# A change to a kernel

A Trainium2 kernel in raw Bass for eight cores. Each change is traced through the code before it is run; then its result is given, and at the end why.

## The inputs

From the reference program:

~~~python
D_MODEL = 2048
BATCH = 1
SEQ = 8192
DEPTH = 1
DEC_BATCH = 4
DEC_SEQ = 2048
HEAD_DIM = 128
N_HEADS_A = 8
N_KV_A = 2
N_HEADS_B = 8
D_A = N_HEADS_A * HEAD_DIM
D_KV_A = N_KV_A * HEAD_DIM
D_B = N_HEADS_B * HEAD_DIM
D_MIX = D_A + D_B
D_IN = D_A + 2 * D_KV_A + D_A + 4 * D_B
N_META = 16
GRID_W = 64
WIN_R_MAX = 8
WIN_C = 16
Q_BLOCK = 128
ROPE_THETA = 10000.0
EPS = 1e-6
def setup_inputs(seed: int = 0) -> dict:
    key = jax.random.key(seed)
    ks = jax.random.split(key, 12)
    f32 = jnp.float32
    return {
        "x_prompt": jax.random.normal(ks[0], (BATCH, SEQ, D_MODEL), f32),
        "x_sample": jax.random.normal(ks[1], (DEC_BATCH, DEC_SEQ, D_MODEL), f32),
        "meta_tokens": jax.random.normal(ks[2], (N_META, D_MODEL), f32),
        "norm_w": 1.0 + 0.02 * jax.random.normal(ks[3], (DEPTH, D_MODEL), f32),
        "w_in": jax.random.normal(ks[4], (DEPTH, D_MODEL, D_IN), f32) * D_MODEL ** -0.5,
        "q_norm_a": 1.0 + 0.02 * jax.random.normal(ks[5], (DEPTH, HEAD_DIM), f32),
        "k_norm_a": 1.0 + 0.02 * jax.random.normal(ks[6], (DEPTH, HEAD_DIM), f32),
        "q_norm_b": 1.0 + 0.02 * jax.random.normal(ks[7], (DEPTH, HEAD_DIM), f32),
        "k_norm_b": 1.0 + 0.02 * jax.random.normal(ks[8], (DEPTH, HEAD_DIM), f32),
        "rpb": 0.1 * jax.random.normal(ks[9], (DEPTH, N_HEADS_B, 2 * WIN_R_MAX - 1, 2 * WIN_C - 1), f32),
        "w_out": jax.random.normal(ks[10], (DEPTH, D_MIX, D_MODEL), f32) * D_MIX ** -0.5,
    }
~~~

## The kernel

This version passes the check below. Parts that the changes do not touch are left out, as marked.

~~~python
import contextlib
import numpy as np
import concourse.bass as bass
import concourse.mybir as mybir
from concourse.bass_utils import run_bass_kernel_spmd
F32 = mybir.dt.float32
BF16 = mybir.dt.bfloat16
ACT = mybir.ActivationFunctionType
ALU = mybir.AluOpType
AX = mybir.AxisListType
D = 2048
HD = 128
NEG = -30000.0
EPS = 1e-6
NCORES = 8
META = 12
G_QA, G_ZA, G_QB, G_KB, G_VB, G_ZB, G_OUT = 0, 6, 10, 14, 18, 22, 26
C_KV = 1024
SEQS = (
    {"tag": "p", "slots": 12, "own": 2, "nk": 64, "cls": (0, 1, 2, 2, 2, 2, 3, 4), "ncls": 5,
     "kts": [list(range(b, b + 5)) for b in range(8)]},
    {"tag": "s", "slots": 10, "own": 0, "nk": 16, "cls": (0, 1, 2, 2, 2, 2, 2, 2), "ncls": 3,
# ... lines 23 to 25 left out
    def __init__(self):
        self.steps, self.cnt, self.n = [], {}, {}
    def num(self, name):
        self.n[name] = self.n.get(name, 0) + 1
        return self.n[name] - 1
    def get(self, name):
        return self.cnt.get(name, 0)
    def add(self, kind, it, **incs):
        s = dict(it)
        s["kind"], s["at"] = kind, dict(self.cnt)
        for name, by in incs.items():
            self.cnt[name] = self.cnt.get(name, 0) + by
        self.steps.append(s)
def pipe(items, stages):
    n = len(items)
    for t in range(n + max(d for d, _ in stages)):
        for d, fn in stages:
            if 0 <= t - d < n:
                fn(items[t - d])
        yield
def vpos(seq, c):
    return (c + 51) % 64 if c < seq["nk"] else 64
def make_plan():
    P = Plan()
    groups = []
    for _ in SEQS:
        for hp in range(4):
# ... lines 53 to 56 left out
    def cast(g):
        P.add("cast", {"g": g}, dcast=16)
        cast_at[g] = P.get("dcast")
    hold = [True]
    def issue():
        if len(loaded) < len(groups):
            i = len(loaded) % (4 if len(loaded) < 4 else 2)
            g = groups[len(loaded)]
            P.add("wl", {"g": g, "slot": i, "cast": cast_at.get(g)}, **{f"dw{i}": 16})
            loaded.append((i, P.get(f"dw{i}")))
    used = [0]
    def next_w(g):
        while not hold[0] and len(loaded) < used[0] + 2 and len(loaded) < len(groups):
            issue()
        assert groups[used[0]] == g
        used[0] += 1
        return loaded[used[0] - 1]
# ... lines 74 to 76 left out
    def load(it):
        if it.get("src"):
            it["x"] = P.num("x")
            P.add("load", {**it, "bias_free": free["pr"][0]}, **{f"dxf{it['x'] % 2}": 16})
    def sq(it):
        if it.get("src"):
            P.add("sq", {**it, "pv_free": r_free[0]["pv"] if "vt" in it else P.get("pv")}, xst=3)
    def sc(it):
        if it.get("src"):
            P.add("sc", it, xb=1)
    def tr(it):
        if it.get("src"):
            it["pair"] = P.num("pair") % 2
            P.add("tr", it, xtr=1)
            it["xtr"] = P.get("xtr")
    def trev_a(it):
        if it.get("src"):
            P.add("trev", {**it, "chunks": (0, 8)})
            it["chunks"] = (8, 16)
    def trev(it):
        if it.get("src"):
            P.add("trev", {**it, "pfree": it.get("pfree", P.get("proj"))}, **{f"pr{it['pair']}": 1})
            xT[it["slot"]] = (f"pr{it['pair']}", P.get(f"pr{it['pair']}"))
    def pj(it):
        if it.get("first"):
            it["grp"]["w"] = next_w(it["grp"]["g"])
        it["pu"] = P.num("u") % 2
        P.add("pj", {**it, "w": it["grp"]["w"], "xT": xT.get(it.get("slot"))}, proj=1)
        it["proj"] = P.get("proj")
    def ev(it):
        pu = it["pu"]
        if it["what"] == "qk":
            it["k"] = P.num("k")
        if it["what"] == "z":
            P.add("zev", it, **{f"ev{pu}": 1})
        else:
            P.add("ev", it, **{f"ev{pu}": 1})
        it["ev"] = (f"ev{pu}", P.get(f"ev{pu}"))
    def rope(it):
        if it.get("rope"):
            it["r"] = P.num("rope") % 4
            it["bex_free"] = r_free[0]["bex"]
            P.add("rope", it, **{f"drope{it['r']}": 16})
            it["rope_at"] = P.get(f"drope{it['r']}")
    def kst(it):
        if it["what"] == "qk":
            P.add("kst", it, qst=4, qp={0: 1, 1: 4}.get(it["g"], 0))
            it["qst"], it["qp"] = P.get("qst"), P.get("qp")
    def qtok(it):
        if it["what"] == "qk":
            P.add("qtok", it, qr=1 if it["g"] == 0 else 0, qt=1)
    def qtr(it):
        if it["what"] == "qk":
            P.add("qtr", it, ttr=1)
            it["ttr"] = P.get("ttr")
    def qcp(it):
        if it["what"] == "qk":
            P.add("qcp", it, tcp=1)
    def kv(it):
        it["pu"] = P.num("u") % 2
        it["k"] = P.num("k")
        it["r_free"] = dict(r_free[0] if it["t"] < 13 else P.cnt)
        for name in ("sc", "pv", "xtr", "asc"):
            it["r_free"][name] = it["r_free"].get(name, 0)
        P.add("kv", {**it, "xT": xT[it["slot"]]}, proj=1)
        it["proj"] = P.get("proj")
    def vev(it):
        P.add("vev", it, vev=1)
        it["vev"] = P.get("vev")
    def kev(it):
        P.add("kev", it, **{f"ev{it['pu']}": 1})
        it["ev"] = (f"ev{it['pu']}", P.get(f"ev{it['pu']}"))
    marks = {"out": 0, "aproj": 0}
    r_free = [{}]
    free = {"sc": [0, 0], "pv": [0, 0], "xtr": [0, 0], "pr": [(0, 0), (0, 0)]}
    def bproj(seq, hp, by_tile=False):
        P.add("ones_b", {"hp": hp, "pv_at": P.get("pv")})
        own, n = seq["own"], seq["slots"]
        items = []
        for name, g, slots in (("KBT", G_KB, list(range(n)) + [META]), ("VBE", G_VB, list(range(n)) + [META]),
                               ("QTB", G_QB, range(own, own + 8)), ("ZGB", G_ZB, range(own, own + 8))):
            grp = {"g": g + hp}
            for i, slot in enumerate(slots):
                items.append({"dst": name, "slot": slot, "grp": grp, "first": i == 0, "hp": hp, "j": i if name[0] in "QZ" else slot,
                              "what": {"K": "qk", "Q": "qk", "V": "v", "Z": "z"}[name[0]], "g": {"K": 3, "Q": 2}.get(name[0], 0) if name[0] in "KQ" else None,
                              "sc_free": free["sc"][hp % 2], "pv_free": free["pv"][hp % 2], "xtr_free": free["xtr"][hp % 2]})
        if by_tile:
            n = seq["slots"] + 1
            items = [it for pair in zip(items[:n], items[n:2 * n]) for it in pair] + items[2 * n:]
            yield from pipe(items, [(6, qtr), (0, pj), (4, qtok), (1, ev), (1, kst), (6, qcp)])
            return
        yield from pipe(items, [(3, qtr), (0, pj), (1, ev), (1, kst), (2, qtok), (3, qcp)])
    def bias(seq, hp):
        P.add("bias", {"hp": hp, "tag": seq["tag"], "ncls": seq["ncls"], "pr": free["pr"][hp % 2], "out": marks["out"]}, **{f"dbias{hp % 2}": 16})
    def battn(seq, hp, gen, inside, after):
# ... lines 172 to 174 left out
        for n, it in enumerate(items):
            it.update(ready)
            it["pv_free"] = pv0 + max(0, n - 2)
        def bs(it):
            it["pair"] = P.num("pair") % 2
            it["i"] = P.num("b")
            P.add("bs", it, sc=1)
            it["sc"] = P.get("sc")
        def badd(it):
            P.add("badd", it, **{f"pr{it['pair']}": 1})
            it["add"] = (f"pr{it['pair']}", P.get(f"pr{it['pair']}"))
        def bexp(it):
            P.add("bexp", it, bex=1)
            it["bex"] = P.get("bex")
        def bpv(it):
            P.add("bpv", it, pv=1)
            it["pv"] = P.get("pv")
        def bfin(it):
            P.add("bfin", it, rl=1, og=1)
# ... lines 194 to 200 left out
            next(gen, None)
        free["sc"][hp % 2], free["pv"][hp % 2] = P.get("sc"), P.get("pv")
        free["pr"][hp % 2] = (P.get("pr0"), P.get("pr1"))
        o = {"src": "ZGB", "hp": hp, "pair": P.num("pair") % 2, "pfree": marks["out"]}
        P.add("tr", {**o, "og": P.get("og")}, xtr=1)
        o["xtr"] = P.get("xtr")
        P.add("trev", o, **{f"pr{o['pair']}": 1})
        free["xtr"][hp % 2] = P.get("xtr")
    def kvphase(seq):
        nk = seq["nk"]
        items = []
        for t in range(nk + 1):
            it = {"t": t, "np": 128 if t < nk else 16, "what": "qk", "g": 1, "dst": "KAT", "tag": seq["tag"], "rope": (seq["tag"], t), "vt": vpos(seq, t)}
            if t == nk and seq["tag"] == "p":
                it.update(src=("p", META), slot=10 + t % 2, plain=True)
            elif t == nk:
                it["slot"] = META
            elif seq["tag"] == "p":
                it.update(src=("xall", t), slot=10 + t % 2, plain=True)
            elif t < 10:
                it["slot"] = t
            else:
                it.update(src=("rest", t - 10), slot=8 + t % 2)
            items.append(it)
        yield from pipe(items, [(0, load), (3, tr), (5, vev), (3, trev), (5, kev), (2, rope), (5, kst), (2, sc), (1, sq), (6, qtok),
                                (7, qtr), (7, qcp), (4, kv)])
    def aproj(seq):
        P.add("qrope", {"tag": seq["tag"]}, gq=1)
        items = []
        for what, g in (("qk", G_QA), ("z", G_ZA)):
            for hp in range(4):
                grp = {"g": g + hp}
                for j in range(8):
                    items.append({"dst": "QTA" if what == "qk" else "ZGA", "slot": seq["own"] + j, "j": j, "grp": grp, "first": j == 0, "hp": hp,
                                  "what": what, "g": 0, "tag": seq["tag"], "rope": False})
        yield from pipe(items, [(4, qtr), (0, pj), (1, ev), (3, qtok), (1, kst), (4, qcp)])
    def aattn(seq):
# ... lines 238 to 244 left out
        def score(it):
            it["i"] = P.num("a")
            it["tri"] = P.num("tri") % 2
            P.add("as", it, asc=1)
            it["asc"] = P.get("asc")
            P.add("aexp", it, **{f"tx{it['tri']}": 1})
            it["exp"] = (f"tx{it['tri']}", P.get(f"tx{it['tri']}"))
        def apv(it):
            P.add("apv", it, pv=1)
            if it["end"]:
                P.add("aoev", {**it, "pv": P.get("pv"), "e": P.num("oe") % 2}, oev=1, rl=1, og=1)
        todo = [g for g in groups[26:34] + groups[34:50] + groups[50:58] if g not in cast_at] if seq["tag"] == "p" else []
        for n, _ in enumerate(pipe(units, [(0, score), (2, apv)])):
            if todo and n % 11 == 1:
                cast(todo.pop(0))
        for h2 in range(4):
            o = {"src": "OGA", "h2": h2, "pair": P.num("pair") % 2}
            P.add("tr", {**o, "og": P.get("og")}, xtr=1)
            o["xtr"] = P.get("xtr")
            P.add("trev", {**o, "pv_at": P.get("pv")}, **{f"pr{o['pair']}": 1})
    def outproj(seq):
        ot = (P.get("pr0"), P.get("pr1"))
        items = []
        for n in range(8):
            grp = {"g": G_OUT + n}
            for j in range(8):
                items.append({"what": "out", "grp": grp, "first": j == 0, "j": j, "n": n, "tag": seq["tag"], "own": seq["own"], "ot": ot})
        def xres(it):
            it["y"] = P.num("y") % 4
            P.add("xres", it, **{f"dxr{it['y']}": 16})
            it["xres"] = P.get(f"dxr{it['y']}")
        def yst(it):
            P.add("yst", it, **{f"dout{it['y']}": 16})
        yield from pipe(items, [(4, ev), (4, yst), (0, xres), (3, pj)])
    def norms(seq, ticks=1):
        slots = list(range(seq["slots"])) + ([META] if seq["tag"] == "p" else [])
        items = [{"src": (seq["tag"], s), "slot": s, "pfree": marks["aproj"]} for s in slots]
        if ticks == 1:
            yield from pipe(items, [(0, load), (3, tr), (3, trev), (2, sc), (1, sq)])
        else:
            spread = [it if n == 0 else {} for it in items for n in range(ticks)]
            yield from pipe(spread, [(8, tr), (8, trev_a), (9, trev), (6, sc), (4, sq), (0, load)])
# ... lines 287 to 307 left out
        for hp in range(3):
# ... lines 309 to 336 left out
def build_program():
    P = make_plan()
    nc = bass.Bass("TRN2", target_bir_lowering=False)
    es = contextlib.ExitStack()
    def dram(name, shape, kind="ExternalInput", dt=F32):
        return nc.dram_tensor(name, list(shape), dt, kind=kind).ap()
# ... lines 343 to 350 left out
    wbf = nc.dram_tensor("wbf", [G_OUT + 8, 128, 16 * 256], BF16).ap()
# ... lines 352 to 356 left out
    with es:
        base = (nc.sbuf_base + 63) // 64 * 64
        cursor = [base]
        def place(name, shape, dt, offset=None):
            size = int(np.prod(shape[1:])) * (4 if dt == F32 else 2)
            if offset is None:
                offset = cursor[0]
                cursor[0] += (size + 31) // 32 * 32
            return nc.alloc_sbuf_tensor_at(name, list(shape), dt, offset=offset)
        def area(size):
            cursor[0] += (size + 31) // 32 * 32
            return cursor[0] - (size + 31) // 32 * 32
        identb = place("identb", [128, 128], BF16)
# ... lines 370 to 374 left out
        st = [place(f"st{i}", [128, 4], F32) for i in range(2)]
# ... lines 376 to 382 left out
        QR = {"p": place("QRp", [128, 8, 2, 128], F32, o_xt), "s": place("QRs", [128, 8, 2, 128], F32, o_xt + 10 * 4096)}
        OTB = place("OTB", [128, 8, 1024], BF16)
        o_og = area(16384)
        OGA = place("OGA", [128, 8, 1024], BF16, o_og)
        wkv = place("wkv", [128, 16, 512], BF16, o_og)
        ws += [place(f"ws{i}", [128, 16, 256], BF16, o_og + 8192 * (i - 2)) for i in (2, 3)]
        o_x = area(25600)
        xf = [place(f"xf{i}", [128, D], F32, o_x + 8192 * i) for i in range(2)]
        xb = [place(f"xb{i}", [128, D], BF16, o_x + 16384 + 4096 * i) for i in range(2)]
        QTA = place("QTA", [128, 8, 1024], BF16, o_x)
        PT = [place(f"PT{i}", [128, 1536], BF16, o_x + 16384 + 3072 * i) for i in range(3)]
        PTB = [place(f"PTB{i}", [128, 768], BF16, o_x + 16384 + 1536 * i) for i in range(3)]
        o_r = area(66656)
        KAT = place("KAT", [128, 2, 8208], BF16, o_r)
        VAE = place("VAE", [128, 65, 2, 130], BF16, o_r + 32832)
        KBT = [place(f"KBT{i}", [128, 2, 13 * 128], BF16, o_r + 21760 * i) for i in range(2)]
        VBE = [place(f"VBE{i}", [128, 13, 2, 130], BF16, o_r + 21760 * i + 6656) for i in range(2)]
        QTB = [place(f"QTB{i}", [128, 2, 1024], BF16, o_r + 21760 * i + 13440) for i in range(2)]
        ZGB = [place(f"ZGB{i}", [128, 8, 256], BF16, o_r + 21760 * i + 17536) for i in range(2)]
        BIAS = [place("BIAS0", [128, 5, 2, 768], BF16, o_x), place("BIAS1", [128, 5, 2, 768], BF16, o_r + 43520)]
        OTA = place("OTA", [128, 8, 1024], BF16, o_r + 43520)
        rpbt = place("rpbt", [128, 3720], F32, o_r + 43520)
        o_g = area(13312)
        gsqt = place("gsqt", [128, 512], F32, o_g)
# ... lines 407 to 411 left out
        SB = [place(f"SB{i}", [128, 768], F32, o_g + 3072 * i) for i in range(2)]
        SB3 = [place(f"SB3_{i}", [128, 768], F32, o_r + 3584 + 3072 * i) for i in range(2)]
        PTB3 = [place(f"PTB3_{i}", [128, 768], BF16, o_r + 9728 + 1536 * i) for i in range(3)]
        OE = [place(f"OE{i}", [128, 2, 2, 129], F32, o_g + 2112 * i) for i in range(2)]
# ... lines 416 to 418 left out
        psA = es.enter_context(nc.psum_tensor("psA", [128, 6, 512], F32))
        psB = es.enter_context(nc.psum_tensor("psB", [128, 2, 512], F32))
        names = ["dcast", "dcr", "sh", "wsc", "dqr", "gq", "dc", "dcp", "ini", "iniA", "dwk", "xst", "xb", "xtr", "pr0", "pr1", "tx0", "tx1", "proj", "ev0", "ev1", "vev", "qst", "qp", "qr",
                 "qt", "ttr", "tcp", "sc", "bex", "pv", "rl", "og", "asc", "oev"]
        names += [f"{n}{i}" for n in ("dxf", "dbias") for i in range(2)] + [f"{n}{i}" for n in ("drope", "dxr", "dout", "dw") for i in range(4)]
        sem = {n: es.enter_context(nc.semaphore(n)) for n in names}
        class Engine:
            def __init__(self, e):
                self.e, self.passed = e, {}
            def wait_ge(self, name, value):
                if value > self.passed.get(name, 0):
                    self.passed[name] = value
                    self.e.wait_ge(sem[name], value)
        def proj_bank(pu):
            return psA[:, 5, :] if pu == 0 else psB[:, 0, :]
        def pair_bf(p):
            return psA[:, 2 * p:2 * p + 2, :].bitcast(BF16).rearrange("p a n -> p (a n)")
        def pair_f(p):
            return psA[:, 2 * p:2 * p + 2, :].rearrange("p a n -> p (a n)")
        psT = psB[:, 1, :].bitcast(BF16)
        psOB = psA[:, 4, 0:129]
        def pso(j):
            return psB[:, j // 2, (j % 2) * 256:(j % 2) * 256 + 129]
        def heads(t):
            return t.rearrange("p (h d) -> p h d", h=2)
        def rows(s):
            name, t = s["src"]
            src = {"xall": xall, "rest": xrest, "p": xloc["p"], "s": xloc["s"]}[name]
            return src[t * 128:(t + 1) * 128, :]
        def qk_dst(s):
            if s["dst"] == "KAT":
                return KAT[:, :, s["t"] * 128:s["t"] * 128 + s["np"]]
            j = s["j"]
            if s["dst"] == "QTA":
                return QTA[:, 2 * s["hp"]:2 * s["hp"] + 2, j * 128:(j + 1) * 128]
            return (KBT if s["dst"] == "KBT" else QTB)[s["hp"] % 2][:, :, j * 128:(j + 1) * 128]
        def sync_program():
            sp, SP = Engine(nc.sync), nc.sync
            SP.dma_start(out=normw[:], in_=normw_t[:, :]).then_inc(sem["dc"], 16)
            SP.dma_start(out=gt[:].rearrange("p g d -> p (g d)"), in_=gains[0:1, :].partition_broadcast(128)).then_inc(sem["dc"], 16)
            for s in P.steps:
                at = lambda n: s["at"].get(n, 0)
                kind = s["kind"]
                if kind == "load":
                    i = s["x"] % 2
                    sp.wait_ge("xb", s["x"] - 1)
                    sp.wait_ge("asc", at("asc"))
                    sp.wait_ge("pr0", s["bias_free"][0])
                    sp.wait_ge("pr1", s["bias_free"][1])
                    SP.dma_start(out=xf[i][:], in_=rows(s)).then_inc(sem[f"dxf{i}"], 16)
                elif kind == "rpb":
                    SP.dma_start(out=rpbt[:], in_=rpbf[0:1, :].partition_broadcast(128)).then_inc(sem["dcr"], 16)
                elif kind == "qrld":
                    sp.wait_ge("proj", s["row_free"])
                    SP.dma_start(out=QR[s["tag"]][:], in_=ropes[s["tag"] + "q"][0:8, :, :, :].rearrange("j p a d -> p j a d")).then_inc(sem["dqr"], 16)
                elif kind == "rope":
                    r = s["r"]
                    sp.wait_ge("qp", at("qp"))
                    sp.wait_ge("qr", at("qr"))
                    sp.wait_ge("bex", s["bex_free"])
                    src = ropes[s["rope"][0]][s["rope"][1], :, :, :]
                    SP.dma_start(out=rope_t[r][:], in_=src).then_inc(sem[f"drope{r}"], 16)
# ... lines 481 to 490 left out
        def pool_program():
            po, POOL = Engine(nc.gpsimd), nc.gpsimd
            POOL.dma_start(out=identb[:], in_=identd[:, :]).then_inc(sem["dcp"], 16)
            for s in P.steps:
                at = lambda n: s["at"].get(n, 0)
                kind = s["kind"]
                if kind == "wl":
                    po.wait_ge("proj", at("proj"))
                    src = w_grp
                    if s["cast"]:
                        po.wait_ge("dcast", s["cast"])
                        src = wbf
                    POOL.dma_start(out=ws[s["slot"]][:].rearrange("p c n -> p (c n)"), in_=src[s["g"], :, :]).then_inc(sem[f"dw{s['slot']}"], 16)
                elif kind == "cast":
                    po.wait_ge("asc", at("asc"))
                    POOL.dma_start(out=wbf[s["g"], :, :], in_=w_grp[s["g"], :, :]).then_inc(sem["dcast"], 16)
                elif kind == "wkv":
                    po.wait_ge("xtr", at("xtr"))
                    po.wait_ge("proj", at("proj"))
                    POOL.dma_start(out=wkv[:].rearrange("p c n -> p (c n)"), in_=w_kv[:, :]).then_inc(sem["dwk"], 16)
                elif kind == "bias":
                    hp = s["hp"]
                    po.wait_ge("pr0", s["pr"][0])
                    po.wait_ge("pr1", s["pr"][1])
                    po.wait_ge("xb", at("xb"))
                    po.wait_ge("proj", s["out"])
                    po.wait_ge("sh", 4 if hp == 1 else 0)
                    dst = BIAS[hp % 2][:].rearrange("p c h n -> p (c h n)")[:, 0:s["ncls"] * 1536]
                    POOL.dma_start(out=dst, in_=biases[s["tag"]][hp, :, :, :].rearrange("p c n -> p (c n)")).then_inc(sem[f"dbias{hp % 2}"], 16)
                elif kind == "kst" and s["g"] == 0:
                    k, b = s["k"] % 3, s["k"] % 2
# ... lines 522 to 554 left out
        def act_program():
# ... lines 556 to 558 left out
            ac.wait_ge("iniA", 1)
            ACTE.activation(out=negc[:], in_=negc[:], func=ACT.Exp, scale=0.5).then_inc(sem["iniA"], 1)
            for s in P.steps:
                at = lambda n: s["at"].get(n, 0)
                kind = s["kind"]
                if kind == "sq":
                    x, i = s["x"], s["x"] % 2
                    ac.wait_ge(f"dxf{i}", 16 * (x // 2 + 1))
                    ac.wait_ge("xtr", at("xtr"))
                    ac.wait_ge("pv", s["pv_free"])
                    ACTE.activation(out=xb[i][:], in_=xf[i][:], func=ACT.Square, accum_out=st[i][:, 0:1]).then_inc(sem["xst"], 1)
                    ac.wait_ge("xst", 3 * x + 1)
                    ACTE.activation(out=st[i][:, 1:2], in_=st[i][:, 0:1], func=ACT.Ln, scale=1.0 / D, bias=epst[:]).then_inc(sem["xst"], 1)
                    ac.wait_ge("xst", 3 * x + 2)
                    ACTE.activation(out=st[i][:, 2:3], in_=st[i][:, 1:2], func=ACT.Exp, scale=-0.5).then_inc(sem["xst"], 1)
                elif kind == "kev":
                    k = s["k"]
                    ac.wait_ge("vev", s["vev"])
                    ac.wait_ge("qt", k - 2)
                    ACTE.copy(out=wk[k % 3][:], in_=proj_bank(s["pu"])[:, 0:256]).then_inc(sem[f"ev{s['pu']}"], 1)
                elif kind == "kst":
                    k, q0 = s["k"] % 3, at("qst")
# ... lines 581 to 583 left out
                    for h in range(2):
                        hs = slice(h * 128, (h + 1) * 128)
                        ACTE.activation(out=junk[:, hs], in_=wk[k][:, hs], func=ACT.Square, accum_out=w[:, h:h + 1]).then_inc(sem["qst"], 1)
                    ac.wait_ge("qst", q0 + 2)
                    ACTE.activation(out=w[:, 2:4], in_=w[:, 0:2], func=ACT.Ln, scale=1.0 / HD, bias=epst[:]).then_inc(sem["qst"], 1)
                    ac.wait_ge("qst", q0 + 3)
                    ACTE.activation(out=w[:, 4:6], in_=w[:, 2:4], func=ACT.Exp, scale=-0.5).then_inc(sem["qst"], 1)
                elif kind == "zev":
                    ac.wait_ge("proj", s["proj"])
                    if s["dst"] == "ZGB":
                        ac.wait_ge("xtr", s["xtr_free"])
                        dst = ZGB[s["hp"] % 2][:, s["j"], :]
                    else:
                        ac.wait_ge("xtr", at("xtr"))
                        dst = OGA[:, s["j"], s["hp"] * 256:(s["hp"] + 1) * 256]
                    ACTE.activation(out=dst, in_=proj_bank(s["pu"])[:, 0:256], func=ACT.Silu).then_inc(sem[f"ev{s['pu']}"], 1)
                elif kind == "bexp":
                    n = 128 * len(s["kts"])
                    ac.wait_ge(*s["add"])
                    ac.wait_ge("sh", 4)
                    ac.wait_ge("pv", s["pv_free"])
                    ac.wait_ge("xtr", at("xtr"))
                    ACTE.activation(out=(PTB3 if s["hp"] == 3 else PTB)[s["i"] % 3][:, 0:n], in_=(SB3 if s["hp"] == 3 else SB)[s["i"] % 2][:, 0:n], func=ACT.Exp, bias=negc[:, 1:2]).then_inc(sem["bex"], 1)
                elif kind == "aexp":
                    p = s["i"] % 3
# ... lines 609 to 622 left out
        def dve_program():
# ... lines 624 to 634 left out
            sc = float(HD) ** -0.5
            DVE.tensor_scalar(out=gt[:, 0, :], in0=gt[:, 0, :], scalar1=sc, scalar2=None, op0=ALU.mult).then_inc(ini, 1)
            DVE.tensor_scalar(out=gt[:, 2, :], in0=gt[:, 2, :], scalar1=sc, scalar2=None, op0=ALU.mult).then_inc(ini, 1)
            dv.wait_ge("ini", N_INI)
            for s in P.steps:
                at = lambda n: s["at"].get(n, 0)
                kind = s["kind"]
                if kind == "sc":
                    i = s["x"] % 2
                    dv.wait_ge("xst", 3 * s["x"] + 3)
                    DVE.tensor_scalar(out=xb[i][:], in0=xf[i][:], scalar1=st[i][:, 2:3], scalar2=None, op0=ALU.mult).then_inc(sem["xb"], 1)
                elif kind == "shift":
                    sh = sem["sh"]
                    dv.wait_ge("dcr", 16)
                    DVE.tensor_reduce(out=gmx[:, 4:5], in_=rpbt[:], axis=AX.X, op=ALU.max).then_inc(sh, 1)
                    dv.wait_ge("sh", 1)
                    DVE.tensor_scalar(out=gmx[:, 5:6], in0=gmx[:, 4:5], scalar1=0.0, scalar2=None, op0=ALU.max).then_inc(sh, 1)
                    dv.wait_ge("iniA", 2)
                    dv.wait_ge("sh", 2)
# ... lines 654 to 661 left out
                elif kind == "qrope":
# ... lines 663 to 668 left out
                    for h2 in range(2):
                        ins = DVE.tensor_tensor(out=sv[:, :, :, h2, :], in0=sv[:, :, :, h2, :],
                                                in1=gv[:, :, 1 - h2, :].unsqueeze(1).broadcast_to([128, 8, 2, 32]), op=ALU.mult)
                    ins.then_inc(gq, 1)
                elif kind == "trev":
                    dv.wait_ge("xtr", s["xtr"])
                    pr = sem[f"pr{s['pair']}"]
                    if s["src"] == "ZGB":
                        dv.wait_ge("proj", s["pfree"])
                        DVE.tensor_copy(out=OTB[:, 2 * s["hp"]:2 * s["hp"] + 2, :].rearrange("p h t -> p (h t)"), in_=pair_bf(s["pair"])).then_inc(pr, 1)
                    elif s["src"] == "OGA":
                        dv.wait_ge("pv", s["pv_at"])
                        DVE.tensor_copy(out=OTA[:, 2 * s["h2"]:2 * s["h2"] + 2, :].rearrange("p h t -> p (h t)"), in_=pair_bf(s["pair"])).then_inc(pr, 1)
                    elif s.get("plain"):
                        dv.wait_ge("proj", s["pfree"])
                        DVE.tensor_copy(out=xnT[:, s["slot"], :, :].rearrange("p c t -> p (c t)"), in_=pair_bf(s["pair"])).then_inc(pr, 1)
                    else:
                        c0, c1 = s.get("chunks", (0, 16))
                        dv.wait_ge("proj", s.get("pfree", 0))
                        ins = DVE.tensor_tensor(out=xnT[:, s["slot"], c0:c1, :], in0=pair_bf(s["pair"]).rearrange("p (c t) -> p c t", c=16)[:, c0:c1, :],
                                                in1=normw[:, c0:c1].unsqueeze(2).broadcast_to([128, c1 - c0, 128]), op=ALU.mult)
                        if c1 == 16:
                            ins.then_inc(pr, 1)
                elif kind == "ones_b":
                    if s["hp"] < 2:
# ... lines 694 to 697 left out
                    done = sem[f"ev{s['pu']}"]
# ... lines 699 to 704 left out
                        DVE.tensor_copy(out=VBE[s["hp"] % 2][:, s["slot"], :, 0:128], in_=heads(src)).then_inc(done, 1)
# ... lines 706 to 748 left out
                elif kind == "badd":
                    n, i = 128 * len(s["kts"]), s["i"]
                    dv.wait_ge("sc", s["sc"])
                    dv.wait_ge(f"dbias{s['hp'] % 2}", s["dbias"])
                    dv.wait_ge("bex", i - 1)
                    for y in range(4):
                        dv.wait_ge(f"dout{y}", at(f"dout{y}"))
                    DVE.tensor_tensor(out=(SB3 if s["hp"] == 3 else SB)[i % 2][:, 0:n], in0=pair_f(s["pair"])[:, 0:n], in1=BIAS[s["hp"] % 2][:, s["cls"], s["hl"], 0:n],
                                      op=ALU.add).then_inc(sem[f"pr{s['pair']}"], 1)
                elif kind == "bfin":
                    z = ZGB[s["hp"] % 2][:, s["b"], s["hl"] * 128:(s["hl"] + 1) * 128]
                    dv.wait_ge("pv", s["pv"])
                    dv.wait_ge("ev0", s["z"][0])
                    dv.wait_ge("ev1", s["z"][1])
                    dv.wait_ge("og", at("og"))
                    DVE.reciprocal(out=rl[:, 0:1], in_=psOB[:, 128:129]).then_inc(sem["rl"], 1)
                    dv.wait_ge("rl", at("rl") + 1)
                    DVE.scalar_tensor_tensor(out=z, in0=psOB[:, 0:128], scalar=rl[:, 0:1], in1=z, op0=ALU.mult, op1=ALU.mult).then_inc(sem["og"], 1)
                elif kind == "aoev":
                    o = OE[s["e"]]
# ... lines 769 to 773 left out
                    dv.wait_ge("oev", at("oev") + 1)
                    dv.wait_ge("og", at("og"))
                    DVE.reciprocal(out=rl[:].rearrange("p (a b c) -> p a b c", a=2, b=2), in_=o[:, :, :, 128:129]).then_inc(sem["rl"], 1)
                    dv.wait_ge("rl", at("rl") + 1)
                    for j in range(4):
                        z = OGA[:, s["qc"] * 4 + j, s["h"] * 128:(s["h"] + 1) * 128]
                        ins = DVE.scalar_tensor_tensor(out=z, in0=o[:, j // 2, j % 2, 0:128], scalar=rl[:, j:j + 1], in1=z, op0=ALU.mult, op1=ALU.mult)
                    ins.then_inc(sem["og"], 1)
        def pe_program():
            pe, PE = Engine(nc.tensor), nc.tensor
            pe.wait_ge("dcp", 16)
            for s in P.steps:
                at = lambda n: s["at"].get(n, 0)
                kind = s["kind"]
                if kind == "tr":
                    p = s["pair"]
                    pe.wait_ge(f"pr{p}", at(f"pr{p}"))
                    pe.wait_ge("tx0", at("tx0"))
                    pe.wait_ge("tx1", at("tx1"))
                    if s["src"] in ("ZGB", "OGA"):
                        pe.wait_ge("og", s["og"])
                    else:
                        pe.wait_ge("xb", s["x"] + 1)
                    for c in range(16):
                        if s["src"] == "ZGB":
                            blk = ZGB[s["hp"] % 2][:, c % 8, (c // 8) * 128:(c // 8) * 128 + 128]
                        elif s["src"] == "OGA":
                            h = 2 * s["h2"] + c // 8
                            blk = OGA[:, c % 8, h * 128:(h + 1) * 128]
                        else:
                            blk = xb[s["x"] % 2][:, c * 128:(c + 1) * 128]
                        ins = PE.transpose(out=pair_bf(p)[:, c * 128:(c + 1) * 128], in_=blk, identity=identb[:])
                    ins.then_inc(sem["xtr"], 1)
                elif kind in ("pj", "kv"):
                    pu = s["pu"]
                    pe.wait_ge(f"ev{pu}", at(f"ev{pu}"))
                    pe.wait_ge("tx1" if pu == 0 else "oev", at("tx1") if pu == 0 else at("oev"))
                    if kind == "kv":
                        pe.wait_ge("dwk", at("dwk"))
# ... lines 813 to 815 left out
                    else:
                        slot, ready = s["w"]
                        pe.wait_ge(f"dw{slot}", ready)
                        w, n = ws[slot], 256
                        if s["what"] == "out":
                            pe.wait_ge("pr0", s["ot"][0])
                            pe.wait_ge("pr1", s["ot"][1])
                        else:
                            pe.wait_ge(*s["xT"])
                    for c in range(16):
# ... lines 826 to 829 left out
                        ins = PE.matmul(proj_bank(pu)[:, 0:n], lhsT=lhs, rhs=w[:, c, :], start=(c == 0), stop=(c == 15))
                    ins.then_inc(sem["proj"], 1)
                elif kind == "qtr":
                    pe.wait_ge("qt", s["k"] + 1)
# ... lines 834 to 847 left out
                    ins.then_inc(sem["sc"], 1)
# ... lines 849 to 858 left out
                    ins.then_inc(sem["pv"], 1)
# ... lines 860 to 884 left out
                    ins.then_inc(sem["pv"], 1)
# ... lines 886 to 891 left out
N_INI = 7
def _rope_tables(rows, cols):
    half = 64
    inv = (10000.0 ** (-np.arange(0, half, 2, dtype=np.float32) / half)).astype(np.float32)
    ar = rows.astype(np.float32)[:, None] * inv[None, :]
    ac = cols.astype(np.float32)[:, None] * inv[None, :]
    cr, sr, cc, sc = np.cos(ar), np.sin(ar), np.cos(ac), np.sin(ac)
    C = np.concatenate([cr, cr, cc, cc], axis=1)
    S = np.concatenate([-sr, sr, -sc, sc], axis=1)
    return np.stack([C, S], axis=1).astype(np.float32)
def _tile_rope(T):
    p = np.arange(128)
    return _rope_tables(2 * T + p // 64, p % 64)
def _meta_rope():
    r = np.zeros((128,), np.int64) - 1
    c = np.arange(128) % 16
    return _rope_tables(r, c)
def _tables(tag, rows, tiles, copied, rpb):
# ... lines 910 to 913 left out
    for b in range(8):
        if seq["cls"].index(seq["cls"][b]) != b:
            continue
        T = tiles[seq["own"] + b]
        qr, qc = 2 * T + p[None, :] // 64, p[None, :] % 64
# ... lines 919 to 929 left out
_NC_CACHE = {}
def kernel(x_prompt, x_sample, meta_tokens, norm_w, w_in, q_norm_a, k_norm_a, q_norm_b, k_norm_b, rpb, w_out):
# ... lines 932 to 943 left out
    def tile(xs, t):
        return xs[t * 128:(t + 1) * 128]
# ... lines 946 to 962 left out
        order = [15 - t if hi else t for t in range(16)]
# ... lines 964 to 975 left out
    for i in range(NCORES):
# ... lines 977 to 979 left out
        for j in range(8):
            T = 15 - j if hi else j
# ... lines 982 to 984 left out
~~~

## The check

Each version is built for the chip and then run in the instruction-level simulator with its race detector on. The run must end, and the outputs must be finite and agree with the reference within bounds. A version can fail by a data race, a semaphore race, a deadlock, NaN or inf, wrong values, a read of memory that it has not written, or a refusal by the build. The simulator fills memory that was never written with NaN and refuses most reads of bytes that still belong to an earlier tile. The race detector takes semaphore waits and drains, with what follows from them, as order. Queue order serves between TensorE's matmuls and transposes, except in the row-tile case below; on another engine it does not order a compute instruction's write after an earlier compute instruction's read, whatever the distance. It also counts as data races, when nothing orders them, two engines on one PSUM bank and 32-partition quadrant, reads included; two matmuls from different row tiles of one tiling mode into one bank and quadrant; and two Pool instructions in which different Q7 cores both read or both write the same 16 partitions, the cores being counted from each operand's start partition. A wait on an engine's compute instruction covers its earlier compute instructions. Most reads of SBUF or PSUM bytes last written under another tensor's name are refused, padding included.

## Change 1, to the kernel above

~~~diff
--- before.py
+++ after.py
@@ -148,7 +148,7 @@
         it["ev"] = (f"ev{it['pu']}", P.get(f"ev{it['pu']}"))
     marks = {"out": 0, "aproj": 0}
     r_free = [{}]
-    free = {"sc": [0, 0], "pv": [0, 0], "xtr": [0, 0], "pr": [(0, 0), (0, 0)]}
+    free = {"sc": [0, 0], "pv": [0, 0], "zt": [0, 0], "pr": [(0, 0), (0, 0)]}
     def bproj(seq, hp, by_tile=False):
         P.add("ones_b", {"hp": hp, "pv_at": P.get("pv")})
         own, n = seq["own"], seq["slots"]
@@ -159,7 +159,7 @@
             for i, slot in enumerate(slots):
                 items.append({"dst": name, "slot": slot, "grp": grp, "first": i == 0, "hp": hp, "j": i if name[0] in "QZ" else slot,
                               "what": {"K": "qk", "Q": "qk", "V": "v", "Z": "z"}[name[0]], "g": {"K": 3, "Q": 2}.get(name[0], 0) if name[0] in "KQ" else None,
-                              "sc_free": free["sc"][hp % 2], "pv_free": free["pv"][hp % 2], "xtr_free": free["xtr"][hp % 2]})
+                              "sc_free": free["sc"][hp % 2], "pv_free": free["pv"][hp % 2], "zt_free": free["zt"][hp % 2]})
         if by_tile:
             n = seq["slots"] + 1
             items = [it for pair in zip(items[:n], items[n:2 * n]) for it in pair] + items[2 * n:]
@@ -201,11 +201,8 @@
             next(gen, None)
         free["sc"][hp % 2], free["pv"][hp % 2] = P.get("sc"), P.get("pv")
         free["pr"][hp % 2] = (P.get("pr0"), P.get("pr1"))
-        o = {"src": "ZGB", "hp": hp, "pair": P.num("pair") % 2, "pfree": marks["out"]}
-        P.add("tr", {**o, "og": P.get("og")}, xtr=1)
-        o["xtr"] = P.get("xtr")
-        P.add("trev", o, **{f"pr{o['pair']}": 1})
-        free["xtr"][hp % 2] = P.get("xtr")
+        P.add("zt", {"hp": hp, "pfree": marks["out"]}, **{f"dzt{hp % 2}": 16})
+        free["zt"][hp % 2] = P.get(f"dzt{hp % 2}")
     def kvphase(seq):
         nk = seq["nk"]
         items = []
@@ -253,17 +250,14 @@
             P.add("apv", it, pv=1)
             if it["end"]:
                 P.add("aoev", {**it, "pv": P.get("pv"), "e": P.num("oe") % 2}, oev=1, rl=1, og=1)
+                i = P.num("ot") % 4
+                P.add("ot", {**it, "og": P.get("og"), "i": i}, **{f"dot{i}": 16})
         todo = [g for g in groups[26:34] + groups[34:50] + groups[50:58] if g not in cast_at] if seq["tag"] == "p" else []
         for n, _ in enumerate(pipe(units, [(0, score), (2, apv)])):
             if todo and n % 11 == 1:
                 cast(todo.pop(0))
-        for h2 in range(4):
-            o = {"src": "OGA", "h2": h2, "pair": P.num("pair") % 2}
-            P.add("tr", {**o, "og": P.get("og")}, xtr=1)
-            o["xtr"] = P.get("xtr")
-            P.add("trev", {**o, "pv_at": P.get("pv")}, **{f"pr{o['pair']}": 1})
     def outproj(seq):
-        ot = (P.get("pr0"), P.get("pr1"))
+        ot = [(name, P.get(name)) for name in ("dot0", "dot1", "dot2", "dot3", "dzt0", "dzt1")]
         items = []
         for n in range(8):
             grp = {"g": G_OUT + n}
@@ -398,9 +392,11 @@
         KBT = [place(f"KBT{i}", [128, 2, 13 * 128], BF16, o_r + 21760 * i) for i in range(2)]
         VBE = [place(f"VBE{i}", [128, 13, 2, 130], BF16, o_r + 21760 * i + 6656) for i in range(2)]
         QTB = [place(f"QTB{i}", [128, 2, 1024], BF16, o_r + 21760 * i + 13440) for i in range(2)]
-        ZGB = [place(f"ZGB{i}", [128, 8, 256], BF16, o_r + 21760 * i + 17536) for i in range(2)]
+        ZGB = [place(f"ZGB{i}", [128, 2, 1024], BF16, o_r + 21760 * i + 17536) for i in range(2)]
         BIAS = [place("BIAS0", [128, 5, 2, 768], BF16, o_x), place("BIAS1", [128, 5, 2, 768], BF16, o_r + 43520)]
-        OTA = place("OTA", [128, 8, 1024], BF16, o_r + 43520)
+        OTA = place("OTA", [128, 8, 1024], BF16, o_x)
+        xfs = [place(f"xfs{i}", [128, D], F32, o_r + 21760 + 8192 * i) for i in range(2)]
+        xbs = [place(f"xbs{i}", [128, D], BF16, o_r + 43520 + 4096 * i) for i in range(2)]
         rpbt = place("rpbt", [128, 3720], F32, o_r + 43520)
         o_g = area(13312)
         gsqt = place("gsqt", [128, 512], F32, o_g)
@@ -420,7 +416,7 @@
         psB = es.enter_context(nc.psum_tensor("psB", [128, 2, 512], F32))
         names = ["dcast", "dcr", "sh", "wsc", "dqr", "gq", "dc", "dcp", "ini", "iniA", "dwk", "xst", "xb", "xtr", "pr0", "pr1", "tx0", "tx1", "proj", "ev0", "ev1", "vev", "qst", "qp", "qr",
                  "qt", "ttr", "tcp", "sc", "bex", "pv", "rl", "og", "asc", "oev"]
-        names += [f"{n}{i}" for n in ("dxf", "dbias") for i in range(2)] + [f"{n}{i}" for n in ("drope", "dxr", "dout", "dw") for i in range(4)]
+        names += [f"{n}{i}" for n in ("dxf", "dbias", "dzt") for i in range(2)] + [f"{n}{i}" for n in ("drope", "dxr", "dout", "dw", "dot") for i in range(4)]
         sem = {n: es.enter_context(nc.semaphore(n)) for n in names}
         class Engine:
             def __init__(self, e):
@@ -445,6 +441,8 @@
             name, t = s["src"]
             src = {"xall": xall, "rest": xrest, "p": xloc["p"], "s": xloc["s"]}[name]
             return src[t * 128:(t + 1) * 128, :]
+        def row_bufs(s):
+            return (xfs, xbs) if s["src"][0] == "s" else (xf, xb)
         def qk_dst(s):
             if s["dst"] == "KAT":
                 return KAT[:, :, s["t"] * 128:s["t"] * 128 + s["np"]]
@@ -465,7 +463,19 @@
                     sp.wait_ge("asc", at("asc"))
                     sp.wait_ge("pr0", s["bias_free"][0])
                     sp.wait_ge("pr1", s["bias_free"][1])
-                    SP.dma_start(out=xf[i][:], in_=rows(s)).then_inc(sem[f"dxf{i}"], 16)
+                    if s["src"][0] == "s":
+                        sp.wait_ge("pv", at("pv"))
+                    SP.dma_start(out=row_bufs(s)[0][i][:], in_=rows(s)).then_inc(sem[f"dxf{i}"], 16)
+                elif kind == "zt":
+                    hp = s["hp"]
+                    sp.wait_ge("og", at("og"))
+                    sp.wait_ge("proj", s["pfree"])
+                    SP.dma_start_transpose(out=OTB[:, 2 * hp:2 * hp + 2, :].rearrange("p h (b t) -> p (h b) t", b=8),
+                                           in_=ZGB[hp % 2][:].rearrange("p h n -> p (h n)")).then_inc(sem[f"dzt{hp % 2}"], 16)
+                elif kind == "ot":
+                    sp.wait_ge("og", s["og"])
+                    SP.dma_start_transpose(out=OTA[:, s["h"], s["qc"] * 512:(s["qc"] + 1) * 512].rearrange("p (j t) -> p j t", j=4),
+                                           in_=OGA[:, s["h"], s["qc"] * 512:(s["qc"] + 1) * 512]).then_inc(sem[f"dot{s['i']}"], 16)
                 elif kind == "rpb":
                     SP.dma_start(out=rpbt[:], in_=rpbf[0:1, :].partition_broadcast(128)).then_inc(sem["dcr"], 16)
                 elif kind == "qrld":
@@ -513,6 +523,7 @@
                     po.wait_ge("pr0", s["pr"][0])
                     po.wait_ge("pr1", s["pr"][1])
                     po.wait_ge("xb", at("xb"))
+                    po.wait_ge("xtr", at("xtr") if hp == 1 else 0)
                     po.wait_ge("proj", s["out"])
                     po.wait_ge("sh", 4 if hp == 1 else 0)
                     dst = BIAS[hp % 2][:].rearrange("p c h n -> p (c h n)")[:, 0:s["ncls"] * 1536]
@@ -566,7 +577,8 @@
                     ac.wait_ge(f"dxf{i}", 16 * (x // 2 + 1))
                     ac.wait_ge("xtr", at("xtr"))
                     ac.wait_ge("pv", s["pv_free"])
-                    ACTE.activation(out=xb[i][:], in_=xf[i][:], func=ACT.Square, accum_out=st[i][:, 0:1]).then_inc(sem["xst"], 1)
+                    f, o = row_bufs(s)
+                    ACTE.activation(out=o[i][:], in_=f[i][:], func=ACT.Square, accum_out=st[i][:, 0:1]).then_inc(sem["xst"], 1)
                     ac.wait_ge("xst", 3 * x + 1)
                     ACTE.activation(out=st[i][:, 1:2], in_=st[i][:, 0:1], func=ACT.Ln, scale=1.0 / D, bias=epst[:]).then_inc(sem["xst"], 1)
                     ac.wait_ge("xst", 3 * x + 2)
@@ -591,12 +603,13 @@
                 elif kind == "zev":
                     ac.wait_ge("proj", s["proj"])
                     if s["dst"] == "ZGB":
-                        ac.wait_ge("xtr", s["xtr_free"])
-                        dst = ZGB[s["hp"] % 2][:, s["j"], :]
+                        ac.wait_ge(f"dzt{s['hp'] % 2}", s["zt_free"])
+                        dst = ZGB[s["hp"] % 2][:, :, s["j"] * 128:(s["j"] + 1) * 128]
                     else:
-                        ac.wait_ge("xtr", at("xtr"))
-                        dst = OGA[:, s["j"], s["hp"] * 256:(s["hp"] + 1) * 256]
-                    ACTE.activation(out=dst, in_=proj_bank(s["pu"])[:, 0:256], func=ACT.Silu).then_inc(sem[f"ev{s['pu']}"], 1)
+                        for i in range(4):
+                            ac.wait_ge(f"dot{i}", at(f"dot{i}"))
+                        dst = OGA[:, 2 * s["hp"]:2 * s["hp"] + 2, s["j"] * 128:(s["j"] + 1) * 128]
+                    ACTE.activation(out=dst, in_=heads(proj_bank(s["pu"])[:, 0:256]), func=ACT.Silu).then_inc(sem[f"ev{s['pu']}"], 1)
                 elif kind == "bexp":
                     n = 128 * len(s["kts"])
                     ac.wait_ge(*s["add"])
@@ -642,7 +655,8 @@
                 if kind == "sc":
                     i = s["x"] % 2
                     dv.wait_ge("xst", 3 * s["x"] + 3)
-                    DVE.tensor_scalar(out=xb[i][:], in0=xf[i][:], scalar1=st[i][:, 2:3], scalar2=None, op0=ALU.mult).then_inc(sem["xb"], 1)
+                    f, o = row_bufs(s)
+                    DVE.tensor_scalar(out=o[i][:], in0=f[i][:], scalar1=st[i][:, 2:3], scalar2=None, op0=ALU.mult).then_inc(sem["xb"], 1)
                 elif kind == "shift":
                     sh = sem["sh"]
                     dv.wait_ge("dcr", 16)
@@ -673,13 +687,7 @@
                 elif kind == "trev":
                     dv.wait_ge("xtr", s["xtr"])
                     pr = sem[f"pr{s['pair']}"]
-                    if s["src"] == "ZGB":
-                        dv.wait_ge("proj", s["pfree"])
-                        DVE.tensor_copy(out=OTB[:, 2 * s["hp"]:2 * s["hp"] + 2, :].rearrange("p h t -> p (h t)"), in_=pair_bf(s["pair"])).then_inc(pr, 1)
-                    elif s["src"] == "OGA":
-                        dv.wait_ge("pv", s["pv_at"])
-                        DVE.tensor_copy(out=OTA[:, 2 * s["h2"]:2 * s["h2"] + 2, :].rearrange("p h t -> p (h t)"), in_=pair_bf(s["pair"])).then_inc(pr, 1)
-                    elif s.get("plain"):
+                    if s.get("plain"):
                         dv.wait_ge("proj", s["pfree"])
                         DVE.tensor_copy(out=xnT[:, s["slot"], :, :].rearrange("p c t -> p (c t)"), in_=pair_bf(s["pair"])).then_inc(pr, 1)
                     else:
@@ -756,7 +764,7 @@
                     DVE.tensor_tensor(out=(SB3 if s["hp"] == 3 else SB)[i % 2][:, 0:n], in0=pair_f(s["pair"])[:, 0:n], in1=BIAS[s["hp"] % 2][:, s["cls"], s["hl"], 0:n],
                                       op=ALU.add).then_inc(sem[f"pr{s['pair']}"], 1)
                 elif kind == "bfin":
-                    z = ZGB[s["hp"] % 2][:, s["b"], s["hl"] * 128:(s["hl"] + 1) * 128]
+                    z = ZGB[s["hp"] % 2][:, s["hl"], s["b"] * 128:(s["b"] + 1) * 128]
                     dv.wait_ge("pv", s["pv"])
                     dv.wait_ge("ev0", s["z"][0])
                     dv.wait_ge("ev1", s["z"][1])
@@ -776,7 +784,7 @@
                     DVE.reciprocal(out=rl[:].rearrange("p (a b c) -> p a b c", a=2, b=2), in_=o[:, :, :, 128:129]).then_inc(sem["rl"], 1)
                     dv.wait_ge("rl", at("rl") + 1)
                     for j in range(4):
-                        z = OGA[:, s["qc"] * 4 + j, s["h"] * 128:(s["h"] + 1) * 128]
+                        z = OGA[:, s["h"], (s["qc"] * 4 + j) * 128:(s["qc"] * 4 + j + 1) * 128]
                         ins = DVE.scalar_tensor_tensor(out=z, in0=o[:, j // 2, j % 2, 0:128], scalar=rl[:, j:j + 1], in1=z, op0=ALU.mult, op1=ALU.mult)
                     ins.then_inc(sem["og"], 1)
         def pe_program():
@@ -790,19 +798,9 @@
                     pe.wait_ge(f"pr{p}", at(f"pr{p}"))
                     pe.wait_ge("tx0", at("tx0"))
                     pe.wait_ge("tx1", at("tx1"))
-                    if s["src"] in ("ZGB", "OGA"):
-                        pe.wait_ge("og", s["og"])
-                    else:
-                        pe.wait_ge("xb", s["x"] + 1)
+                    pe.wait_ge("xb", s["x"] + 1)
                     for c in range(16):
-                        if s["src"] == "ZGB":
-                            blk = ZGB[s["hp"] % 2][:, c % 8, (c // 8) * 128:(c // 8) * 128 + 128]
-                        elif s["src"] == "OGA":
-                            h = 2 * s["h2"] + c // 8
-                            blk = OGA[:, c % 8, h * 128:(h + 1) * 128]
-                        else:
-                            blk = xb[s["x"] % 2][:, c * 128:(c + 1) * 128]
-                        ins = PE.transpose(out=pair_bf(p)[:, c * 128:(c + 1) * 128], in_=blk, identity=identb[:])
+                        ins = PE.transpose(out=pair_bf(p)[:, c * 128:(c + 1) * 128], in_=row_bufs(s)[1][s["x"] % 2][:, c * 128:(c + 1) * 128], identity=identb[:])
                     ins.then_inc(sem["xtr"], 1)
                 elif kind in ("pj", "kv"):
                     pu = s["pu"]
@@ -818,8 +816,8 @@
                         pe.wait_ge(f"dw{slot}", ready)
                         w, n = ws[slot], 256
                         if s["what"] == "out":
-                            pe.wait_ge("pr0", s["ot"][0])
-                            pe.wait_ge("pr1", s["ot"][1])
+                            for name, value in s["ot"]:
+                                pe.wait_ge(name, value)
                         else:
                             pe.wait_ge(*s["xT"])
                     for c in range(16):
~~~

### Trace

1. Hunks in order.
- `free`: key "xtr" becomes "zt"; bproj items carry `zt_free`.
- battn end: the `tr`/`trev` of ZGB becomes one `zt` step, semaphores dzt0/dzt1.
- aattn: an `ot` step after each `aoev`, semaphores dot0..3; the final OGA `tr`/`trev` loop goes.
- outproj: `ot` lists six semaphore totals.
- Placement: ZGB becomes [128, 2, 1024]; OTA moves to `o_x`; xfs goes to o_r + 21760, xbs to o_r + 43520.
- sync: "s" loads go to xfs with a `pv` wait; `zt` and `ot` are issued as DMA transposes.
- pool: bias of hp 1 also waits `xtr`.
- ACT and DVE: row_bufs in sq and sc; new indices for zev, bfin and aoev.
- PE: `tr` reads only row buffers; outproj waits the list.

2. Is the new layout indexed consistently? zev writes `ZGB[...][:, :, j*128:(j+1)*128]`, shape [128, 2, 128], from `heads(...)` of the same shape. bfin reads head hl, block b. Flattened as (h n), block h*8+b is transposed into OTB row 2hp+h, columns b*128, through `"p h (b t) -> p (h b) t"`. For hp 0, h 1, b 7 that is block 15, OTB[:, 1, 896:1024]. For `ot`, h and qc pick 512 columns in four blocks. These agree. Both operands are bf16 in SBUF with 128 partitions, issued from SP: the Trainium skill's DMA page allows a transpose only on HWDGE, into SBUF, with 2-byte elements. Whether the builder takes a 3-D output is not printed.

3. Do two transpose streams overlap? Both kinds are issued from SP only, so there is one stream. The corruption rule concerns different streams.

4. Does OTA at o_x damage QTA? Both are [128, 8, 1024] bf16 at the same offset. `ot` for (h, qc) writes exactly QTA's (h, qc) bytes, after `og` of that unit. That og follows its oev and pv, hence its exps and scores. Later units read other bytes, provided a unit reads only its own head and half; the score lines are left out, though `s["h"]`, `s["qc"]` in aoev fit this. No fault shown.

5. Who overwrites OTA after p? BIAS0 for s sits at o_x and its DMA has `po.wait_ge("proj", s["out"])`; the lines that set marks["out"] are left out, but the same mark guards OTB against the next sequence. Sample rows with source "s" now use xfs, so they no longer touch o_x. "rest" rows use xf after badd through `bias_free`. Closed as far as printed.

6. Are xfs and xbs free? xfs spans o_r + 21760..38144, over KAT (to 32832) and VAE. Loads wait `asc` and `pv`, covering the attention reads. xbs spans 43520..51712 in VAE; sq waits `pv_free`. BIAS1 later overwrites xbs and waits `xb` and the new `xtr`. KBT1/VBE1 overwrite xfs only in bproj hp 1, after hp 0 projected every slot, each through xT, trev, tr and sc. Closed.

7. Is reuse of ZGB by a later pair ordered? hp 0's `zt` raises dzt0 to 16; hp 2's zev waits `zt_free` = 16. hp 2's `zt` follows its bfin through og, hence the zev, so dzt0's increments are ordered too. For s, hp 0 waits 32. ZGB against ZGB is closed.

8. Who else writes ZGB's bytes? ZGB0 is o_r + 17536..21632. KAT is at o_r with row 8208*2 = 16416 bytes per head, so its head 1 spans 16416..32832. ZGB0 covers columns (17536-16416)/2 = 560 to 2608 of head 1: tiles 4 to 20. ZGB1 is o_r + 39296..43392, inside VAE (from 32832, 520 bytes per position): positions 12 to 20. `vpos` gives (c+51) % 64, so t = 25 goes to position 12 and t = 33 to position 20. In p, kvphase writes each of these after the B heads whose ZGB lies on its bytes.

9. What keeps those writes behind the reads? Before, the ZGB reads were PE transposes counted in `xtr`, and the kv step hands its consumers `for name in ("sc", "pv", "xtr", "asc")` as r_free. Waiting xtr covered ZGB. Now the read is a DMA on SP finishing with dzt. xtr no longer counts it, and og says only that bfin has written ZGB, not that the DMA has read it. The DMA page says that the completion semaphore is what gives the order; issuing does not.

10. Does another semaphore carry dzt's completion to the KAT and VAE writers? dzt is waited on in two places: zev with dst ZGB, and outproj's list. In p the last ZGB0 read is hp 2's `zt` (dzt0 = 32). hp 3's zev waits dzt1 = 16, from hp 1; none in p waits dzt0 = 32. hp 3's `zt` (dzt1 = 32) likewise has no waiter before outproj, which follows kvphase, aproj and aattn. aproj's zev waits dot, not dzt. SP's later loads follow the `zt` in issue order only. So tile 4's KAT write is unordered with hp 2's DMA read, and t = 25's V write with hp 3's.

11. Could a left-out line close it? The V and KAT copies lie in left-out DVE lines. The diff leaves them unchanged, and dzt is a new name, so they cannot name it literally. r_free is a copy of the whole count dictionary, so a consumer looping over every key would pick dzt up; but the four names filled with `get(name, 0)` show access by those keys. That filling would be useless to a loop.

12. Does OGA have the same gap? wkv and the next zev overwrite OGA after p. outproj waits all four dots, its matmuls raise proj, and wkv waits proj; zev waits dot directly. Closed.

13. Finding. Moving ZGB's read from PE to a DMA dropped the xtr edge guarding KAT and VAE in the first sequence, and no dzt wait replaces it. Missing order shows on every schedule, since the detector counts semaphore order rather than timing. Less certain is the 3-D transpose form at build time. Data would probably be right in practice, the transposes being issued well before the overwrites, so wrong values rank below. The forecast is a data race between a `zt` read of ZGB and a KAT or VAE write in p's kvphase.

Verdict before the run: it fails with a data race (chance of passing: 9 in 100).

### Result

The version failed with a data race.

~~~text
RaceCondition: Single-core race (core 0)
WRITE(wkv_66) without proper synchronization with prior op READ(OGA_65) that updates dot0 to 16, but this WRITE only waited on dot0 >= 0. Both are SDMA packets (numbered per (queue, engine) ring, over the whole run, in the order their producers registered them): prior is packets on HWDGE queue of SP (qSPDynamicHW) engines 0,1,2,3,4,5,6,7,8,9,10,11,12,13,14,15 (#151 on engine 0); current is packets on SWDGE queue 0 (qPoolDynamic) engines 0,1,2,3,4,5,6,7,8,9,10,11,12,13,14,15 (#63 on engine 0): different DMA queues, and nothing but a waited semaphore orders packets across queues. Remedy: wait th [cut]
Prior Instruction I-426 :  SP DmaTransposeAnt out=[dt.bfloat16@OTA_92_set:[[8192, 128], [128, 4], [1, 128]]] in=[dt.bfloat16@OGA_65_set:[[8192, 128], [1, 512]]] tile_src_rows=16 tile_src_cols=128  update:S[dot0]+=16
Current Instruction I-1765 :  PL DMACopy out=[dt.bfloat16@wkv_66_set:[[8192, 128], [1, 8192]]] in=[dt.float32@w_kv_set:[[8192, 128], [1, 8192]]] queue=qPoolDynamic mode=Copy oob_is_err=True cce_op=AluOpType.bypass single_packet=False ant_dge_precooked=False  update:S[dwk]+=16
~~~

## Trying a fix

The message names a pair that step 12 held closed. The read is I-426, SP's `ot` transpose of `OGA`, first on `dot0` (16). The write is I-1765, Pool's load of `wkv`, which shares `o_og` with `OGA`; it waited only for `dot0 >= 0`. The remedy text is cut. The `wkv` branch waits `xtr` and `proj`. The removed `tr` of `OGA` was counted in `xtr`; the new `ot` is counted in `dot0` to `dot3`. `proj` could carry them only if an out-projection `pj` preceded the `wkv` step, so that step likely comes first. A repair must make Pool wait for all four counts planned before `wkv`; SP issue order gives none of this. Steps 9 and 10 show the same loss for `ZGB` under `KAT` and `VAE`: `dzt` reaches neither writer. A wait before the `kv` matmuls covers both, as their copies use that product.

~~~diff
--- before.py
+++ after.py
@@ -516,4 +516,6 @@
                     POOL.dma_start(out=wbf[s["g"], :, :], in_=w_grp[s["g"], :, :]).then_inc(sem["dcast"], 16)
                 elif kind == "wkv":
+                    for i in range(4):
+                        po.wait_ge(f"dot{i}", at(f"dot{i}"))
                     po.wait_ge("xtr", at("xtr"))
                     po.wait_ge("proj", at("proj"))
@@ -809,4 +811,6 @@
                     if kind == "kv":
                         pe.wait_ge("dwk", at("dwk"))
+                        pe.wait_ge("dzt0", at("dzt0"))
+                        pe.wait_ge("dzt1", at("dzt1"))
                         pe.wait_ge("wsc", at("wsc"))
                         pe.wait_ge(*s["xT"])
~~~

Sixteen `ot` steps give each dot semaphore 64, so `wkv` follows every read of `OGA`. The `kv` wait reaches the V and K copies through `proj`. Both name only earlier steps, so no cycle arises, and later increments follow the counted ones through `zev`. The risks are a left-out writer of `VAE` that does not wait for `proj`, such as one for its ones columns, another hidden user of `xtr`, and wrong values from the transposes. The first two weigh most. Chance of passing: 70 in 100.

The patched version passed the check.

The run confirms that with both hunks the race is gone, though not on a chip. The `wkv` waits cure it. The `kv` waits were not tested alone and likely add more order than needed. "`dzt` reaches neither writer" passes over SP's later row loads, whose completion likely shows that the reads of `zt` are done. "SP issue order gives none of this" and "must" are too strong as well: on a shared ring a later `ot` writes after an earlier one has read, so a wait for the last `ot` likely covers the earlier reads; Pool still needs a wait that covers that one. That `wkv` comes first and that sixteen `ot` steps exist rest on left-out lines.

## Why change 1 failed

The rule that decides, from the check and the Trainium skill's DMA page: DMAs on different queues are ordered by a waited completion semaphore, not by issue. In the passing kernel PE transposes read `OGA`, the last of each `tr` step raising `xtr`, and Pool's `po.wait_ge("xtr", at("xtr"))` kept the load behind them. The full dot counts say that the transposes have landed, so their reads are done. A chip could give wrong values without them, since the load may replace `OGA` before it is transposed; not run.

The trace in hindsight. The forecast named the right kind of failure, but by a wrong cause. Step 13 chose `ZGB` against `KAT` or `VAE`; the run reported `OGA` against `wkv`.
Step 12, "wkv waits proj", closed the real fault: the wait is for `at("proj")`, a planned count, and it rested on the unprinted place of the `wkv` step.
Step 10, "in issue order only", is too weak: within one ring a later packet's write comes after an earlier packet's read. A later SP row load that uses the same 16 rings, waited through dxf, thus likely covers the read of `zt`, and step 13's finding likely falls with it. Its sentence that missing order shows on every schedule is not refuted. Step 11 rested on left-out lines. The build accepted the 3-D transpose, settling step 2's doubt.

To carry over. When a buffer's reader moves from an engine to a DMA issued from SP, as here, list every tensor placed on the same bytes and check that the waits of each overwriter on a compute engine or on another DMA queue carry the new completion semaphore, or that of a later DMA on all the same rings, directly or through what follows from them. A wait on a planned count covers only steps planned before it.
